# A change to a kernel

A Trainium2 kernel in Tile for eight cores. Each change is traced through the code before it is run; then its result is given, and at the end why.

## The reference

~~~python
import jax, jax.numpy as jnp
from jax import lax
import numpy as np
D_MODEL = 1024
BATCH = 1
SEQ = 1024
DEPTH = 1
CHUNK = 64
N_MEM = 256
HGRN_HEADS = 4
HGRN_DK = 128
HGRN_DV = 128
HGRN_QK = HGRN_HEADS * HGRN_DK
HGRN_WIDTH = HGRN_HEADS * HGRN_DV
SB_HEADS = 8
SB_HEAD_DIM = 64
SB_WIDTH = SB_HEADS * SB_HEAD_DIM
SB_BLOCK = 128
XATTN_HEADS = 4
XATTN_HEAD_DIM = D_MODEL // XATTN_HEADS
D_FF = ((8 * D_MODEL // 3 + 255) // 256) * 256
EPS = 1e-6
IN_SIZES = (HGRN_QK, HGRN_QK, HGRN_WIDTH, HGRN_WIDTH, SB_WIDTH, SB_WIDTH, SB_WIDTH)
IN_OFFSETS = tuple(int(v) for v in np.cumsum(IN_SIZES)[:-1])
D_IN = int(sum(IN_SIZES))
kernel_name = 'hybrid_hgrn2_stickbreaking_xattn_block'
def rms_norm(x, gain):
    xf = x.astype(jnp.float32)
    y = xf * lax.rsqrt(jnp.mean(xf * xf, axis=-1, keepdims=True) + EPS)
    return (y * gain.astype(jnp.float32)).astype(x.dtype)
def hgrn2_mixer(q, f_pre, i, g, lb, norm_gain):
    B, T, _ = q.shape
    nc = T // CHUNK
    f32 = jnp.float32
    lbf = lb.astype(f32)
    q = jax.nn.silu(q.astype(f32))
    f = lbf + (1.0 - lbf) * jax.nn.sigmoid(f_pre.astype(f32))
    k = 1.0 - f
    log_f = jnp.log(f)
    def to_chunks(t, d):
        return t.reshape(B, nc, CHUNK, HGRN_HEADS, d).transpose(1, 0, 3, 2, 4)
    qc = to_chunks(q, HGRN_DK)
    kc = to_chunks(k, HGRN_DK)
    lfc = to_chunks(log_f, HGRN_DK)
    vc = to_chunks(i.astype(f32), HGRN_DV)
    tri = jnp.tril(jnp.ones((CHUNK, CHUNK), dtype=bool))[:, :, None]
    def step(S, xs):
        q_c, k_c, lf_c, v_c = xs
        b = jnp.cumsum(lf_c, axis=-2)
        diff = b[:, :, :, None, :] - b[:, :, None, :, :]
        decay = jnp.where(tri, jnp.exp(jnp.where(tri, diff, 0.0)), 0.0)
        scores = jnp.einsum('bhtd,bhsd,bhtsd->bhts', q_c, k_c, decay)
        o = (jnp.einsum('bhts,bhsv->bhtv', scores, v_c)
             + jnp.einsum('bhtd,bhdv->bhtv', q_c * jnp.exp(b), S))
        b_last = b[:, :, -1:, :]
        S = (jnp.exp(b_last[:, :, 0, :])[..., None] * S
             + jnp.einsum('bhsd,bhsv->bhdv', k_c * jnp.exp(b_last - b), v_c))
        return S, o
    S0 = jnp.zeros((B, HGRN_HEADS, HGRN_DK, HGRN_DV), f32)
    _, o = lax.scan(step, S0, (qc, kc, lfc, vc))
    o = o.transpose(1, 0, 3, 2, 4).reshape(B, T, HGRN_HEADS, HGRN_DV)
    o = rms_norm(o, norm_gain.reshape(HGRN_HEADS, HGRN_DV)).reshape(B, T, HGRN_WIDTH)
    return (o * jax.nn.silu(g.astype(f32))).astype(g.dtype)
def stick_breaking_mixer(q, k, v):
    B, T, _ = q.shape
    f32 = jnp.float32
    nq = T // SB_BLOCK
    scale = SB_HEAD_DIM ** -0.5
    qh = q.astype(f32).reshape(B, T, SB_HEADS, SB_HEAD_DIM).transpose(0, 2, 1, 3)
    kh = k.astype(f32).reshape(B, T, SB_HEADS, SB_HEAD_DIM).transpose(0, 2, 1, 3)
    vh = v.astype(f32).reshape(B, T, SB_HEADS, SB_HEAD_DIM).transpose(0, 2, 1, 3)
    qb = qh.reshape(B, SB_HEADS, nq, SB_BLOCK, SB_HEAD_DIM).transpose(2, 0, 1, 3, 4)
    key_pos = jnp.arange(T)
    def block(args):
        q_blk, blk = args
        z = jnp.einsum('bhqd,bhkd->bhqk', q_blk, kh) * scale
        q_pos = blk * SB_BLOCK + jnp.arange(SB_BLOCK)
        causal = key_pos[None, :] < q_pos[:, None]
        log_rest = jnp.where(causal, jax.nn.log_sigmoid(-z), 0.0)
        between = lax.cumsum(log_rest, axis=3, reverse=True) - log_rest
        log_a = jax.nn.log_sigmoid(z) + between
        a = jnp.where(causal, jnp.exp(log_a), 0.0)
        return jnp.einsum('bhqk,bhkd->bhqd', a, vh)
    o = lax.map(block, (qb, jnp.arange(nq)))
    o = o.transpose(1, 0, 3, 2, 4).reshape(B, T, SB_WIDTH)
    return o.astype(q.dtype)
def cross_attention(h, m, w_q, w_kv, w_o):
    B, T, _ = h.shape
    f32 = jnp.float32
    q = (h @ w_q).reshape(B, T, XATTN_HEADS, XATTN_HEAD_DIM)
    k, v = jnp.split(m @ w_kv, 2, axis=-1)
    k = k.reshape(B, N_MEM, XATTN_HEADS, XATTN_HEAD_DIM)
    v = v.reshape(B, N_MEM, XATTN_HEADS, XATTN_HEAD_DIM)
    s = jnp.einsum('bthd,bnhd->bhtn', q.astype(f32), k.astype(f32)) * (XATTN_HEAD_DIM ** -0.5)
    p = jax.nn.softmax(s, axis=-1)
    o = jnp.einsum('bhtn,bnhd->bthd', p, v.astype(f32)).reshape(B, T, D_MODEL)
    return o.astype(h.dtype) @ w_o
def swiglu(h, w_in, w_out):
    gate, up = jnp.split(h @ w_in, 2, axis=-1)
    return (jax.nn.silu(gate) * up) @ w_out
def setup_float32(seed: int = 0) -> dict:
    key = jax.random.key(0)
    ks = jax.random.split(key, 20)
    def w(k, shape, fan_in):
        return jax.random.normal(k, shape, jnp.float32) * fan_in ** -0.5
    def gain(k, shape):
        return 1.0 + 0.02 * jax.random.normal(k, shape, jnp.float32)
    return dict(
        x=jax.random.normal(ks[0], (BATCH, SEQ, D_MODEL), jnp.float32),
        mem=jax.random.normal(ks[1], (BATCH, N_MEM, D_MODEL), jnp.float32),
        g_mix=gain(ks[2], (DEPTH, D_MODEL)),
        w_in=w(ks[3], (DEPTH, D_MODEL, D_IN), D_MODEL),
        lb_table=0.5 * jax.random.normal(ks[4], (DEPTH + 1, HGRN_QK), jnp.float32),
        g_hgrn=gain(ks[5], (DEPTH, HGRN_WIDTH)),
        w_gate=w(ks[6], (DEPTH, D_MODEL, 2 * D_MODEL), D_MODEL),
        w_proj_a=w(ks[7], (DEPTH, HGRN_WIDTH, D_MODEL), HGRN_WIDTH),
        w_proj_b=w(ks[8], (DEPTH, SB_WIDTH, D_MODEL), SB_WIDTH),
        w_out=w(ks[9], (DEPTH, D_MODEL, D_MODEL), D_MODEL),
        g_xattn=gain(ks[10], (DEPTH, D_MODEL)),
        g_mem=gain(ks[11], (DEPTH, D_MODEL)),
        w_xq=w(ks[12], (DEPTH, D_MODEL, D_MODEL), D_MODEL),
        w_xkv=w(ks[13], (DEPTH, D_MODEL, 2 * D_MODEL), D_MODEL),
        w_xo=w(ks[14], (DEPTH, D_MODEL, D_MODEL), D_MODEL),
        g_ffn=gain(ks[15], (DEPTH, D_MODEL)),
        w_ffn_in=w(ks[16], (DEPTH, D_MODEL, 2 * D_FF), D_MODEL),
        w_ffn_out=w(ks[17], (DEPTH, D_FF, D_MODEL), D_FF),
        g_final=gain(ks[18], (D_MODEL,)),
    )
def reference_float32(x, mem, g_mix, w_in, lb_table, g_hgrn, w_gate, w_proj_a, w_proj_b, w_out,
              g_xattn, g_mem, w_xq, w_xkv, w_xo, g_ffn, w_ffn_in, w_ffn_out, g_final):
    lb_all = jnp.cumsum(jax.nn.softmax(lb_table.astype(jnp.float32), axis=0), axis=0)
    for l in range(DEPTH):
        h = rms_norm(x, g_mix[l])
        q_a, f_a, i_a, o_a, q_b, k_b, v_b = jnp.split(h @ w_in[l], IN_OFFSETS, axis=-1)
        y_a = hgrn2_mixer(q_a, f_a, i_a, o_a, lb_all[l], g_hgrn[l])
        y_b = stick_breaking_mixer(q_b, k_b, v_b)
        gate_a, gate_b = jnp.split(jax.nn.sigmoid(h @ w_gate[l]), 2, axis=-1)
        merged = gate_a * (y_a @ w_proj_a[l]) + gate_b * (y_b @ w_proj_b[l])
        x = x + merged @ w_out[l]
        x = x + cross_attention(rms_norm(x, g_xattn[l]), rms_norm(mem, g_mem[l]),
                                w_xq[l], w_xkv[l], w_xo[l])
        x = x + swiglu(rms_norm(x, g_ffn[l]), w_ffn_in[l], w_ffn_out[l])
    return rms_norm(x, g_final)
_drawn_inputs = setup_float32
def setup_float32(seed=0):
    import zlib
    import numpy as np
    out = dict(_drawn_inputs(seed))
    spreads = {}
    factors = {'g_mix': 4.231,
     'lb_table': 2.915,
     'g_hgrn': 8.0,
     'g_xattn': 8.0,
     'g_mem': 8.0,
     'g_ffn': 14.431,
     'g_final': 8.453}
    for name, (base, spread) in spreads.items():
        noise = np.random.default_rng([zlib.crc32(name.encode()), seed]).standard_normal(out[name].shape)
        drawn = base * np.exp(spread * noise) if base else spread * noise
        out[name] = __import__('jax').numpy.asarray(drawn.astype(out[name].dtype))
    for name, factor in factors.items():
        out[name] = (out[name] * factor).astype(out[name].dtype)
    return out
def setup_inputs():
    return {k: jnp.asarray(v).astype(jnp.bfloat16) for k, v in setup_float32(0).items()}
def reference(**inputs):
    out = reference_float32(**{k: v.astype(jnp.float32) for k, v in inputs.items()})
    return jax.tree.map(lambda v: v.astype(jnp.bfloat16), out)
~~~

## The kernel

This version passes the check below. Parts that the changes do not touch are left out, as marked.

~~~python
import numpy as np
from concourse import mybir
import concourse.bass as bass
from concourse.libnrt import PhysicalAddress, get_dma_mask_from_physical, logical_to_physical_core_id
BF = mybir.dt.bfloat16
HF = mybir.dt.float16
F32 = mybir.dt.float32
U16 = mybir.dt.uint16
AF = mybir.ActivationFunctionType
ALU = mybir.AluOpType
AX = mybir.AxisListType
RG = [list(range(8))]
EPS = 1e-6
CORES = ("core_a", "core_b", "hbm")
def input_shard_spec():
    return {"w_gate": (None, None, CORES)}
def _consts():
    i = np.arange(128)
    eye = (i[:, None] == i[None, :]).astype(np.float32)
    later = -(i[:, None] >= i[None, :]).astype(np.float32)
    neg = -np.ones((128, 128), np.float32)
    pos = np.ones((128, 128), np.float32)
# ... lines 23 to 25 left out
    masks = []
# ... lines 27 to 32 left out
def kernel(tc, ins, outs):
# ... lines 34 to 36 left out
    V, S, G, T = nc.vector, nc.scalar, nc.gpsimd, nc.tensor
# ... lines 38 to 41 left out
    def load(out, in_, eng=None, depth=4):
        d = (eng or nc.sync).dma_start(out=out, in_=in_)
        if len(window) >= depth:
            tc.add_manual_dep(d.ins, window[-depth].ins.name, sync_dep, reason="prefetch window")
        window.append(d)
        return d
    def after(a, b):
        tc.add_manual_dep(a.ins, b.ins.name, order_dep, reason="order")
        return a
# ... lines 51 to 55 left out
    ):
        rot = tc.sbuf_pool(name="rot", bufs=2)
        rp = rot.__enter__()
        def bank():
            return pp.tile([128, 512], F32, name="bank", tag="bank")
        def zbank():
            return pq.tile([128, 512], F32, name="zbank", tag="z")
        tables = []
        def table(*prev):
            t = S.preload_act_table_set("natural_log_exp_and_others")
            for p in prev:
                after(t, p)
            tables.append(t)
        def after_table(a):
            return after(a, tables[-1])
        table()
        def at(name, shape, dt, off):
            return wp.tile(shape, dt, name=name, offset=off)
        def c4(ap):
            return ap.rearrange("p (c t) -> p c t", t=128)
        x_sb = []
        xin = ins["x"][0]
        wi = ins["w_in"][0].rearrange("(k p) n -> p k n", p=128)
        def load_x(j):
            t = at("x%d" % j, [128, 1024], BF, 2048 * j)
            x_sb.append(t)
            return load(t[:], xin[j * 128:(j + 1) * 128, :], depth=8)
        def load_rows(w, nm, step):
            v = ins[nm][0].rearrange("(k p) n -> p k n", p=128)
            for k in range(0, v.shape[1], step):
                load(w[:, k:k + step, :], v[:, k:k + step, :])
        cb = kp.tile([128, 768], HF, name="cb")
        ident, later, neg, _, strict, fill = (cb[:, i * 128:(i + 1) * 128] for i in range(6))
        idb = kp.tile([128, 128], BF, name="idb")
        gr = kp.tile([32, 128], BF, name="gr")
        lr = kp.tile([2, 128], BF, name="lr")
        oneb = kp.tile([128, 128], BF, name="oneb")
# ... lines 93 to 97 left out
        def load_gain(i):
            nm = ("g_mix", "g_xattn", "g_mem", "g_ffn")[i]
            nc.sync.dma_start(out=gr[8 * i:8 * i + 8, :], in_=ins[nm][0].rearrange("(k p) -> k p", p=128))
        pid = nc.partition_id()
# ... lines 102 to 121 left out
        ghb = kp.tile([128, 128], BF, name="ghb")
        load(ghb[:], ins["g_hgrn"][0:1, bass.ds(head * 128, 128)].to_broadcast([128, 128]))
        cm = kp.tile([128, 1024], U16, name="cm")
        load(cm[:], cm_d[:])
        eps = kp.tile([128, 1], F32, name="eps")
        V.memset(eps[:], EPS)
        ones32 = kp.tile([128, 128], F32, name="ones32")
        V.memset(ones32[:], 1.0)
        pos_t = kp.tile([128, 128], HF, name="pos_t")
        V.memset(pos_t[:], 1.0)
        pos = pos_t[:]
        zo = kp.tile([128, 2], F32, name="zo")
        V.memset(zo[:, 0:1], 0.0)
        V.memset(zo[:, 1:2], 1.0)
        jm = kp.tile([128, 1], F32, name="jm")
        V.tensor_copy(jm[:], zo[:, bass.ds(half, 1)])
        ss = kp.tile([128, 10], F32, name="ss")
        rs = kp.tile([128, 10], F32, name="rs")
        V.memset(ss[:], 0.0)
        gain = kp.tile([128, 34], F32, name="gain")
        g_mix, g_xat, g_mem, g_ffn = (gain[:, 8 * i:8 * i + 8] for i in range(4))
        lbm = kp.tile([128, 1], F32, name="lbm")
        lbe = kp.tile([128, 2], F32, name="lbe")
        lbs = kp.tile([128, 1], F32, name="lbs")
        lb2 = kp.tile([128, 2], F32, name="lb2")
        nom = kp.tile([128, 1], F32, name="nom")
        gx16 = kp.tile([128, 8], F32, name="gx16")
        rs_own = kp.tile([128, 4], F32, name="rs_own")
        lb0, lb1 = lb2[:, 0:1], lb2[:, 1:2]
        def exchange(dst, src, pattern, repeat=False, stream=None):
            with tc.collective(replica_groups=RG, shared_outs=[dst], sems=1, stream=stream) as cc:
                (recv,) = cc.sems
                kw = {"repeat": pattern} if repeat else {"rearrange": pattern}
                inc = cc.remote_dma_broadcast_einops(dst, src, remote_sem=recv, **kw)
                cc.wait_inc(recv, inc, acquire=[dst])
                return cc.last_trigger
        A2A = "R p S f -> S p R f"
        ALL = "R p f -> S p R f"
# ... lines 160 to 166 left out
        vv = at("vv", [128, 8, 64], HF, 76288)
        def scaled(dst, src, eng, g=None):
            g = g_mix if g is None else g
            return eng.tensor_tensor(dst, src, g.unsqueeze(2).to_broadcast(list(dst.shape)), op=ALU.mult)
        def turn(j):
            for g2 in range(2):
                tp = (pp if g2 else pq).tile([128, 4, 128], BF, name="tp", tag="bank" if g2 else "z")
                for k in range(4):
                    T.transpose(tp[:, k, :], x_sb[j][:, (g2 * 4 + k) * 128:(g2 * 4 + k + 1) * 128], idb[:])
                dst = hT[:, g2 * 4:g2 * 4 + 4, j * 128:(j + 1) * 128]
                if g2 == 0 or j in (5, 7):
                    V.tensor_copy(dst, tp[:])
                else:
                    S.activation(dst, tp[:], AF.Copy)
        gram = [None, None]
        def squares(j, eng):
            if eng is T:
                if j < 2:
                    gram[j] = pp.tile([128, 2, 128], F32, name="gram", tag="bank")
# ... lines 186 to 189 left out
                gd = rp.tile([128, 128], F32, name="gd", tag="sqc")
                V.scalar_tensor_tensor(gd[:], g_, 1.0, idb[:], op0=ALU.mult, op1=ALU.mult, accum_out=ss[:, j:j + 1])
            elif eng is S:
                sq = rp.tile([128, 1024], BF, name="sq", tag="hx")
                S.activation(sq[:], x_sb[j][:], AF.Square, accum_out=ss[:, j:j + 1])
            else:
                sq = rp.tile([128, 1024], BF, name="sqd", tag="sqd", bufs=1)
# ... lines 197 to 199 left out
        def rs_a(h4):
            c = slice(h4 * 4, h4 * 4 + 4)
            after_table(S.activation(rs[:, c], ss[:, c], AF.Ln, scale=1.0 / 1024, bias=eps[:]))
            r_ = S.activation(rs[:, c], rs[:, c], AF.Exp, scale=-0.5)
            dgs[h4] = rp.tile([128, 4, 128], HF, name="dg", tag="ma")
            V.tensor_tensor(dgs[h4][:], idb[:].unsqueeze(1).to_broadcast([128, 4, 128]),
                            rs[:, c].unsqueeze(2).to_broadcast([128, 4, 128]), op=ALU.mult)
            return r_
        def rs_b(h4):
            rb = bank()
            T.matmul(rb[:], pos, dgs[h4][:].rearrange("p a t -> p (a t)"), start=True, stop=True)
            S.activation(rsb[:, h4 * 512:h4 * 512 + 512], rb[:], AF.Copy)
        def sb_qk(hf):
            c = slice(hf * 512, hf * 512 + 512)
            qk = zbank()
            for k in range(8):
                T.matmul(qk[:], ws2[:, k, 0:128], hT[:, k, c], start=(k == 0), stop=(k == 7))
            return qk
        def qk_out(hf, qk):
            c = slice(hf * 512, hf * 512 + 512)
            V.scalar_tensor_tensor(qT[:, c], qk[0:64, :], 0.125, rsb[0:64, c], op0=ALU.mult, op1=ALU.mult)
            V.tensor_tensor(kT[:, c], qk[64:128, :], rsb[64:128, c], op=ALU.mult)
        def sb_v(hf):
            vb = zbank()
            for j in range(4):
                for k in range(8):
                    T.matmul(vb[:, j * 64:(j + 1) * 64], hT[:, k, (hf * 4 + j) * 128:(hf * 4 + j + 1) * 128],
                             ws2[:, k, 128:192], start=(k == 0), stop=(k == 7))
            return vb
        def v_out(hf, vb):
            V.tensor_tensor(vv[:, hf * 4:hf * 4 + 4, :], vb[:, 0:256].rearrange("p (j d) -> p j d", d=64),
                            rs[:, hf * 4:hf * 4 + 4].unsqueeze(2).to_broadcast([128, 4, 64]), op=ALU.mult)
        snd_g = kp.tile([128, 8, 2, 128], HF, name="snd_g", tag="x2")
        gbs = {}
        def gates(hf, i, k0=0, k1=8):
            gb = gbs[hf, i] = gbs.get((hf, i)) or bank()
            for k in range(k0, k1):
                T.matmul(gb[:], wg2[:, k, i * 128:(i + 1) * 128], hT[:, k, hf * 512:hf * 512 + 512],
                         start=(k == 0), stop=(k == 7))
        def gates_out(hf, i):
            S.activation(snd_g[:, hf * 4:hf * 4 + 4, i, :], c4(gbs[hf, i][:]), AF.Copy)
        EN = mybir.EngineType
# ... lines 242 to 246 left out
        gp = pq.tile([128, 34], BF, name="gp", tag="z")
# ... lines 248 to 300 left out
        fp, qp, ip = bank(), bank(), bank()
        def h_cols(dst, i):
            for k in range(8):
                T.matmul(dst[:], wh2[i][:, k, :], hT[:, k, bass.ds(half * 512, 512)], start=(k == 0), stop=(k == 7))
        def h_rows(dst, i):
            for c in range(4):
                h_rows_of(dst, i, c)
        def h_rows_of(dst, i, c):
            for k in range(8):
                T.matmul(dst[:, c * 128:(c + 1) * 128], hT[:, k, bass.ds(half * 512 + c * 128, 128)], wh2[i][:, k, :],
                         start=(k == 0), stop=(k == 7))
# ... lines 312 to 333 left out
        def soft(fn, *deps):
            for d_ in (last_rs, lbx):
                after(fn, d_)
            softs.append(fn)
        def piece(n):
            kb, hf, q0, q1 = order[n]
            W = q1 - q0
# ... lines 341 to 353 left out
        def running(n):
            kb, hf, q0, q1, W, diag, lbf, old = pieces[n]
            if old is None or kb == 0:
                return
            t = sums[n]
            o0 = old[1] - q0
            V.tensor_tensor(t[:, o0:W], lbf[:, o0:W], old[0][:], op=ALU.add)
            if o0:
                V.tensor_copy(t[:, 0:o0], lbf[:, 0:o0])
        sums = {}
        def piece_(n):
            piece(n)
            sums[n] = tot[order[n][1]][0] if order[n][0] > 0 else None
# ... lines 367 to 395 left out
        A = at("A", [128, 4, 128], HF, 12288)
# ... lines 397 to 406 left out
        def t_f32(name):
            if name == "dv0":
                return at(name, [128, 512], F32, 109056)
            if name == "dl":
                return at(name, [128, 512], F32, 102912)
            return wp.tile([128, 512], F32, name=name, tag="dl", bufs=3, offset=49152)
        def t_hf(name):
            return wp.tile([128, 512], HF, name=name, tag="el", bufs=5, offset=2048)
        dvs, evs, zts, sps = {}, {}, {}, {}
        MS = (64, 32, 16, 8, 4, 2, 1, 0)
        def pairs(ap, m):
            return c4(ap).rearrange("p c (n two m) -> p c n two m", two=2, m=m)
        def diffs(li, E):
            m = MS[li]
            dvs[li] = t_f32("dv" if li else "dv0")
            b5 = b[:].rearrange("p (n two m) -> p n two m", two=2, m=m)
            d5 = dvs[li][:].rearrange("p (n two m) -> p n two m", two=2, m=m)
            ref = b5[:, :, 0, m - 1:m].to_broadcast([128, 256 // m, m])
            E.tensor_tensor(d5[:, :, 0, :], ref, b5[:, :, 0, :], op=ALU.subtract)
            E.tensor_tensor(d5[:, :, 1, :], b5[:, :, 1, :], ref, op=ALU.subtract)
        def decays(li):
            evs[li] = t_hf("ev")
            after_table(S.activation(evs[li][:], dvs[li][:], AF.Exp))
        def operands(li):
            m = MS[li]
            zts[li] = wp.tile([128, 512], HF, name="zt", tag="zt", bufs=2, offset=13312)
            for i0, o in ((0, kh), (1, qh)):
                V.tensor_tensor(pairs(zts[li][:], m)[:, :, :, i0, :], pairs(evs[li][:], m)[:, :, :, i0, :],
                                o[:].rearrange("p c (n two m) -> p c n two m", two=2, m=m)[:, :, :, i0, :], op=ALU.mult)
        def level(li):
            sps[li] = bank()
            for c in range(4):
                cc_ = slice(c * 128, (c + 1) * 128)
                l_, r_ = (zts[li][:, cc_], zts[li][:, cc_]) if MS[li] else (kh[:, c, :], qh[:, c, :])
                T.matmul(sps[li][:, cc_], l_, r_, start=True, stop=True)
        def keep_level(li):
            if li < 2:
                m = MS[li]
                for r in range(0, 128, 2 * m):
                    S.copy(A[r:r + m, :, r + m:r + 2 * m], c4(sps[li][:])[r:r + m, :, r + m:r + 2 * m])
                return
            mk = cm[:, li * 128:(li + 1) * 128].unsqueeze(1).to_broadcast([128, 4, 128])
            V.copy_predicated(A[:], mk, c4(sps[li][:]))
# ... lines 450 to 453 left out
        def logits(n):
            kb, hf, q0, q1, W, diag, lbf, old = pieces[n]
            pz = pzs[n] = zbank()
            T.matmul(pz[:, 0:W], kT[:, kb * 128:(kb + 1) * 128], qT[:, q0:q1], start=True, stop=False)
            if old is not None:
                T.matmul(pz[:, old[1] - q0:W], neg, old[0][:], start=False, stop=False, skip_group_check=True)
            if diag:
                T.matmul(pz[:, 0:128], ident, fill, start=False, stop=False, skip_group_check=True)
            T.matmul(pz[:, 0:W], later, lbf[:], start=False, stop=True)
        def weights(n):
            W = pieces[n][4]
            aws[n] = wp.tile([128, 512], HF, name="aw", tag="aw", bufs=2, offset=119136)
            exps.append(after_table(S.activation(aws[n][:, 0:W], pzs[n][:, 0:W], AF.Exp)))
        def values(n):
            kb, hf, q0, q1, W, diag, lbf, old = pieces[n]
            T.matmul(oacc[hf][0:64, q0 - 512 * hf:q1 - 512 * hf], vv[:, kb, :], aws[n][:, 0:W],
                     start=first[hf], stop=(kb == 0), skip_group_check=True)
            first[hf] = False
# ... lines 472 to 508 left out
        tk2 = pp.tile([128, 4, 128], HF, name="tk2", tag="bank")
# ... lines 510 to 561 left out
        gate = kp.tile([128, 16, 128], HF, name="gate")
# ... lines 563 to 569 left out
        xT = kp.tile([128, 8, 128], BF, name="xT")
# ... lines 571 to 598 left out
        oss = kp.tile([128, 4], F32, name="oss")
        ors = kp.tile([128, 4], F32, name="ors")
        for c in range(4):
            osq = rp.tile([128, 128], BF, name="osq", tag="osq")
# ... lines 603 to 615 left out
        ty = pp.tile([128, 4, 128], HF, name="ty", tag="bank")
# ... lines 617 to 628 left out
        mT = kp.tile([128, 8, 256], BF, name="mT")
        for a in range(2):
            for g2 in range(2):
                tm = (pp if g2 else pq).tile([128, 4, 128], BF, name="tm", tag="bank" if g2 else "z")
# ... lines 633 to 635 left out
        for a in range(2):
            sq = rp.tile([128, 1024], BF, name="sq", tag="hx")
# ... lines 638 to 643 left out
        rs_row = kp.tile([128, 128], HF, name="rs_row")
        V.tensor_copy(rs_row[:], rsb[:, bass.ds(pid * 128, 128)])
        def gate_in(a):
            gv = gate[:, a * 8:a * 8 + 8, :]
            V.tensor_tensor(gv, gv, rs_row[:].unsqueeze(1).to_broadcast([128, 8, 128]), op=ALU.mult)
        dgm = rp.tile([128, 2, 128], HF, name="dgm", tag="ma")
# ... lines 650 to 663 left out
        rcv_yb = kp.tile([64, 8, 128], HF, name="rcv_yb", tag="t4")
        yb_sent = exchange(rcv_yb[:], snd_yb[:], A2A, stream="yb")
        yaT = kp.tile([128, 4, 128], HF, name="yaT")
# ... lines 667 to 674 left out
        def load_in(u, off):
            n = min(4, 22 - 4 * u)
            wi_ = at("f_in%d" % u, [128, 8, 2, n * 128], BF, off)
            st_ = 2 if u < 2 else 4
            for b_ in range(2):
                for k in range(0, 8, st_):
                    load(wi_[:, k:k + st_, b_, :], fv[:, k:k + st_, b_, u * 512:u * 512 + n * 128])
            ffn.append([n, wi_, None])
        def load_out(u, off):
            n = ffn[u][0]
            wo_ = ffn[u][2] = at("f_out%d" % u, [128, n, 1024], BF, off)
            for i in range(n):
                d = load(wo_[:, i, :], fo[:, 4 * u + i, :])
                if u == 0 and i == 0:
                    tc.add_manual_dep(d.ins, yb_sent.ins.name, sync_dep, reason="exchange first")
# ... lines 690 to 693 left out
        rsm = rp.tile([128, 256], F32, name="rsm", tag="sqc")
# ... lines 695 to 702 left out
        snd_kv = kp.tile([128, 512], HF, name="snd_kv")
# ... lines 704 to 707 left out
        def gate_on(a):
            gv = gate[:, a * 8:a * 8 + 8, :]
            sg = S.activation(gv, gv, AF.Sigmoid)
            after(sg, sig_table)
            return sg
# ... lines 713 to 715 left out
        ybT = kp.tile([128, 4, 128], HF, name="ybT")
# ... lines 717 to 732 left out
        mT2 = rp.tile([128, 8, 128], HF, name="mT2", tag="mT2", bufs=1)
        mb = rp.tile([128, 8, 128], HF, name="mb", tag="mb", bufs=1)
        for g2, sl, p in proj(w_pa, 4, yaT):
            V.tensor_tensor(mb[:, sl, :], p, gate[:, sl, :], op=ALU.mult)
        for g2, sl, p in proj(w_pb, 4, ybT):
            ma = rp.tile([128, 4, 128], HF, name="ma", tag="ma")
            V.tensor_tensor(ma[:], p, gate[:, 8 + g2 * 4:12 + g2 * 4, :], op=ALU.mult)
            V.tensor_tensor(mT2[:, sl, :], ma[:], mb[:, sl, :], op=ALU.add)
        for k in range(4, 8):
            V.tensor_scalar_mul(w_qv[:, k, :], w_q[:, k, :], gx16[:, k:k + 1])
# ... lines 743 to 745 left out
        class Norm:
            def __init__(self, column=False):
                self.ssp = zbank()
                self.n = 1 if column else 128
                self.rs = rp.tile([128, self.n], F32, name="rsc", tag="rsc%d" % self.n)
                self.sq = []
            def square(self, xs):
                sq = rp.tile([128, 4, 128], BF, name="sqc", tag="sqc")
                S.activation(sq[:], xs, AF.Square)
                self.sq.append(sq)
            def total(self):
                for i in range(8):
                    sq = self.sq[i // 4][:, i % 4, :]
                    l_, r_ = (sq, pos[:, 0:1]) if self.n == 1 else (pos, sq)
                    T.matmul(self.ssp[:, 0:self.n], l_, r_, start=(i == 0), stop=(i == 7))
                after_table(S.activation(self.rs[:], self.ssp[:, 0:self.n], AF.Ln, scale=1.0 / 1024, bias=eps[:]))
                after_table(S.activation(self.rs[:], self.rs[:], AF.Exp, scale=-0.5))
            def all(self, n):
                return self.rs[:].unsqueeze(1).to_broadcast([128, n, 128])
        def residual(src, old, oldg, g, x_, xg_, nrm):
            for g2, sl, p in src:
                for i in range(4):
                    n = g2 * 4 + i
                    V.scalar_tensor_tensor(xg_[:, n, :], p[:, i, :], g[:, n:n + 1], oldg[:, n, :], op0=ALU.mult, op1=ALU.add)
                V.tensor_tensor(x_[:, sl, :], p, old[:, sl, :], op=ALU.add)
                nrm.square(x_[:, sl, :])
        x1h = kp.tile([128, 8, 128], HF, name="x1h", tag="t2")
        n2 = Norm(True)
        for g2, sl, p in proj(w_o, 8, mT2):
            V.tensor_tensor(x1h[:, sl, :], p, xT[:, sl, :], op=ALU.add)
            n2.square(x1h[:, sl, :])
        x1f = kp.tile([128, 8, 128], F32, name="x1f", tag="xg")
        G.tensor_tensor(x1f[:], x1h[:], g_ffn.unsqueeze(2).to_broadcast([128, 8, 128]), op=ALU.mult)
        qx = at("qx", [128, 8, 128], HF, 4096)
        pr = rp.tile([128, 4, 256], HF, name="pr", tag="mT2", bufs=1)
        mx = kp.tile([128, 4], F32, name="mx")
        sm = kp.tile([128, 4], F32, name="sm")
        pT = kp.tile([128, 4, 2, 128], HF, name="pT", tag="t4")
        oT = at("oT", [128, 8, 128], HF, 6144)
        qbk = {}
        scs = []
        def part(bk, w, rhs, g2, kh_, ns=range(4)):
            for n in ns:
                for k in range(kh_ * 4, kh_ * 4 + 4):
                    T.matmul(bk[g2][:, n * 128:(n + 1) * 128], w[:, k, (g2 * 4 + n) * 128:(g2 * 4 + n + 1) * 128],
                             rhs[:, k, :], start=(k == 0 and n == 0), stop=(k == 7), skip_group_check=True)
        def q_out(hd):
            m_ = slice(hd * 2, hd * 2 + 2)
            (V.tensor_copy if hd % 2 else S.copy)(qx[:, m_, :], c4(qbk[hd][:])[:, 0:2, :])
        def query(hd, kh_):
            if kh_ == 0:
                qbk[hd] = zbank()
            for n in range(2):
                for k in range(kh_ * 4, kh_ * 4 + 4):
                    T.matmul(qbk[hd][:, n * 128:(n + 1) * 128], w_qv[:, k, (hd * 2 + n) * 128:(hd * 2 + n + 1) * 128],
                             x1h[:, k, :], start=(k == 0 and n == 0), stop=(k == 7), skip_group_check=True)
        def score(hd):
            scs.append((zbank if hd == 1 else bank)())
            sc = scs[hd][:, 0:256]
            for kk in range(2):
                T.matmul(sc, qx[:, 2 * hd + kk, :], kv[:, 2 * hd + kk, 0:256], start=(kk == 0), stop=(kk == 1))
        def divide(hd):
            h1 = slice(hd, hd + 1)
            V.reciprocal(sm[:, h1], sm[:, h1])
            V.tensor_scalar_mul(pr[:, hd, :], pr[:, hd, :], sm[:, h1])
        def turn_back(g2):
            tpp = pq.tile([128, 4, 128], HF, name="tpp", tag="z")
            for i in range(2):
                for nb in range(2):
                    T.transpose(tpp[:, i * 2 + nb, :], pr[:, g2 * 2 + i, nb * 128:(nb + 1) * 128], ident)
            (S.copy if g2 else V.tensor_copy)(pT[:, g2 * 2:g2 * 2 + 2, :, :].rearrange("p a b t -> p (a b) t"), tpp[:])
        def heads_out(g2):
            op4 = bank()
            for i in range(4):
                mm = g2 * 4 + i
                for nb in range(2):
                    T.matmul(op4[:, i * 128:(i + 1) * 128], kv[:, mm, 256 + nb * 128:384 + nb * 128], pT[:, mm // 2, nb, :],
                             start=(nb == 0), stop=(nb == 1))
            V.tensor_copy(oT[:, g2 * 4:g2 * 4 + 4, :], c4(op4[:]))
        def peak(hd):
            h1 = slice(hd, hd + 1)
            V.tensor_reduce(mx[:, h1], scs[hd][:, 0:256], axis=AX.X, op=ALU.max,
                            negate=True)
            V.tensor_scalar_mul(mx[:, h1], mx[:, h1], n2.rs[:])
        def spread(hd):
            h1 = slice(hd, hd + 1)
            after_table(S.activation(pr[:, hd, :], scs[hd][:, 0:256], AF.Exp, bias=mx[:, h1],
                                     scale=n2.rs[:], accum_out=sm[:, h1]))
        lo, hi = (0, 1), (2, 3)
        query(0, 0)
        query(1, 0)
        query(0, 1)
        q_out(0)
        query(1, 1)
        n2.total()
        score(0)
        q_out(1)
        peak(0)
        spread(0)
        query(2, 0)
        score(1)
        peak(1)
        spread(1)
        divide(0)
        query(2, 1)
        q_out(2)
        query(3, 0)
        score(2)
        divide(1)
        query(3, 1)
        turn_back(0)
        q_out(3)
        peak(2)
        spread(2)
        score(3)
        peak(3)
        spread(3)
        heads_out(0)
        divide(2)
        divide(3)
        load_in(2, 139264)
        load_out(2, 122880)
        xbk = [zbank(), zbank()]
        part(xbk, w_xo, oT, 0, 0)
        turn_back(1)
        part(xbk, w_xo, oT, 1, 0, (0, 1))
        heads_out(1)
        part(xbk, w_xo, oT, 1, 0, (2, 3))
        def xo_out():
            for g2 in range(2):
                part(xbk, w_xo, oT, g2, 1)
                yield g2, slice(g2 * 4, g2 * 4 + 4), c4(xbk[g2][:])
        load_in(3, 32768)
        load_out(3, 131072)
        load_in(4, 72192)
        x2g = kp.tile([128, 8, 128], HF, name="x2g")
        x2b = kp.tile([128, 8, 128], HF, name="x2b", tag="x2")
        n3 = Norm()
        residual(xo_out(), x1h, x1f, g_ffn, x2b, x2g, n3)
        load_in(5, 16384)
        load_out(4, 8192)
        load_out(5, 65536)
        gfb = kp.tile([128, 1024], BF, name="gfb")
        load(gfb[:], ins["g_final"][:].unsqueeze(0).to_broadcast([128, 1024]))
        h3 = kp.tile([128, 8, 128], HF, name="h3", tag="t4")
        yacc = [zbank(), zbank()]
        gbk, hids = {}, {}
        def f_in(u, steps):
            n, wi_, _ = ffn[u]
            if u not in gbk:
                gbk[u] = (bank(), zbank())
            for kk, bsel in steps:
                dst = gbk[u][bsel]
                for i in range(n):
                    for k in range(kk * 4, kk * 4 + 4):
                        T.matmul(dst[:, i * 128:(i + 1) * 128], wi_[:, k, bsel, i * 128:(i + 1) * 128],
                                 (x2g if u == 0 else h3)[:, k, :], start=(k == 0 and i == 0), stop=(k == 7),
                                 skip_group_check=True)
        def glu(u):
            w_ = ffn[u][0] * 128
            gb, ub = gbk[u]
            sl_ = rp.tile([128, 512], HF, name="silu", tag="silu")
            hids[u] = rp.tile([128, 512], BF, name="hid", tag="hid")
            if u == 0:
                gsc = rp.tile([128, 512], F32, name="gsc", tag="hx")
                usc = rp.tile([128, 512], F32, name="usc", tag="hx")
                V.tensor_tensor(c4(gsc[:]), c4(gb[:]), n3.all(4), op=ALU.mult)
                V.tensor_tensor(c4(usc[:]), c4(ub[:]), n3.all(4), op=ALU.mult)
                gb, ub = gsc, usc
            silu = S.activation(sl_[:, 0:w_], gb[:, 0:w_], AF.Silu)
            V.tensor_tensor(hids[u][:, 0:w_], sl_[:, 0:w_], ub[:, 0:w_], op=ALU.mult)
            return silu
        def f_out(u):
            n, _, wo_ = ffn[u]
            for c in range(2):
                for i in range(n):
                    T.matmul(yacc[c][:], hids[u][:, i * 128:(i + 1) * 128], wo_[:, i, c * 512:(c + 1) * 512],
                             start=False, stop=(u == 5 and i == n - 1), skip_group_check=True)
        f_in(0, ((0, 0), (0, 1), (1, 0)))
        n3.total()
        f_in(0, ((1, 1),))
        for g2 in range(2):
            sl = slice(g2 * 4, g2 * 4 + 4)
            V.tensor_tensor(h3[:, sl, :], x2g[:, sl, :], n3.all(4), op=ALU.mult)
        for k in range(8):
            T.matmul(yacc[k // 4][:, k % 4 * 128:(k % 4 + 1) * 128], x2b[:, k, :], ident, start=(k % 4 == 0), stop=False,
                     skip_group_check=True)
        glu(0)
        every = [wp.tile([128, 7, w_], BF, name="every%d" % c, offset=49152 + o_)
                 for c, (w_, o_) in enumerate(((256, 0), (256, 3584), (512, 7168)))]
        straight = ((0, 0), (1, 0), (0, 1), (1, 1))
        for u in range(1, 6):
            f_in(u, straight)
            last_silu = glu(u)
            f_out(u - 1)
        f_out(5)
        for e in every:
            G.memset(e[:], 0.0)
        table(last_silu)
        fss = kp.tile([128, 2], F32, name="fss")
        frs = kp.tile([128, 1], F32, name="frs")
        feps = kp.tile([128, 1], F32, name="feps")
        for c in range(2):
            fsq = rp.tile([128, 512], BF, name="fsq", tag="sqc")
            S.activation(fsq[:], yacc[c][:], AF.Square, accum_out=fss[:, c:c + 1])
        V.tensor_scalar(feps[:], fss[:, 0:1], 1.0 / 1024, EPS, op0=ALU.mult, op1=ALU.add)
        after_table(S.activation(frs[:], fss[:, 1:2], AF.Ln, scale=1.0 / 1024, bias=feps[:]))
        after_table(S.activation(frs[:], frs[:], AF.Exp, scale=-0.5))
        out_v = outs[0][0].rearrange("(r p) d -> p r d", p=128)
        yos, cols = [], [slice(0, 256), slice(256, 512), slice(512, 1024)]
        for c, cs in enumerate(cols):
            w_ = cs.stop - cs.start
            yo = kp.tile([128, w_], BF, name="yo%d" % c, tag="yo%d" % c)
            lo_ = cs.start % 512
            V.scalar_tensor_tensor(yo[:], yacc[cs.start // 512][:, lo_:lo_ + w_], frs[:], gfb[:, cs], op0=ALU.mult,
                                   op1=ALU.mult)
            yos.append(yo)
        with tc.collective(replica_groups=RG, shared_outs=[e[:] for e in every], sems=3, stream="out") as cc:
            for arm in tc.SwitchCoreId([mybir.EngineType.Pool]):
                rank = arm.logical % 8
                first_ = arm.logical - rank
                to = [logical_to_physical_core_id(first_ + r, arm.node_id_4, trn_type="TRN2") for r in range(8)]
                masks = [get_dma_mask_from_physical(to[r], to[0]) for r in range(8)]
                if rank:
                    pa = PhysicalAddress.from_phys(to[0])
                    for c in range(3):
                        cc.remote_dma(every[c][:, rank - 1, :], yos[c][:], remote_sem=cc.sems[c], pid=pa.pnc,
                                      routing_id=pa.rid, dma_engine_mask=masks[rank])
                else:
                    cc.wait_entry_barrier(synchronizes=[e[:] for e in every])
                    for c in range(3):
                        cc.wait_inc(cc.sems[c], sum(m.bit_count() for m in masks[1:]), acquire=[every[c][:]])
        for c in range(3):
            nc.sync.dma_start(out=out_v[:, 0, cols[c]], in_=yos[c][:])
        for c in range(3):
            nc.sync.dma_start(out=out_v[:, 1:8, cols[c]], in_=every[c][:])
        hand.__exit__(None, None, None)
        rot.__exit__(None, None, None)
~~~

## The check

Each version is built for the chip and then run in the instruction-level simulator with its race detector on. The run must end, and the outputs must be finite and agree with the reference within bounds. A version can fail by a data race, a semaphore race, a deadlock, NaN or inf, wrong values, a read of memory that it has not written, or a refusal by the build. The simulator fills memory that was never written with NaN and refuses most reads of bytes that still belong to an earlier tile. Tile gives a tile its slot at its first write; tiles of one tag take their slots in the order in which the code first writes them, while other ready work may be reordered; a deadlock over slots is found when the kernel is built.

## Change 1, to the kernel above

~~~diff
--- before.py
+++ after.py
@@ -791,7 +791,7 @@
                              rhs[:, k, :], start=(k == 0 and n == 0), stop=(k == 7), skip_group_check=True)
         def q_out(hd):
             m_ = slice(hd * 2, hd * 2 + 2)
-            (V.tensor_copy if hd % 2 else S.copy)(qx[:, m_, :], c4(qbk[hd][:])[:, 0:2, :])
+            (S.copy if hd == 3 else V.tensor_copy)(qx[:, m_, :], c4(qbk[hd][:])[:, 0:2, :])
         def query(hd, kh_):
             if kh_ == 0:
                 qbk[hd] = zbank()
@@ -813,7 +813,7 @@
             for i in range(2):
                 for nb in range(2):
                     T.transpose(tpp[:, i * 2 + nb, :], pr[:, g2 * 2 + i, nb * 128:(nb + 1) * 128], ident)
-            (S.copy if g2 else V.tensor_copy)(pT[:, g2 * 2:g2 * 2 + 2, :, :].rearrange("p a b t -> p (a b) t"), tpp[:])
+            (V.tensor_copy if g2 else S.copy)(pT[:, g2 * 2:g2 * 2 + 2, :, :].rearrange("p a b t -> p (a b) t"), tpp[:])
         def heads_out(g2):
             op4 = bank()
             for i in range(4):
@@ -821,7 +821,7 @@
                 for nb in range(2):
                     T.matmul(op4[:, i * 128:(i + 1) * 128], kv[:, mm, 256 + nb * 128:384 + nb * 128], pT[:, mm // 2, nb, :],
                              start=(nb == 0), stop=(nb == 1))
-            V.tensor_copy(oT[:, g2 * 4:g2 * 4 + 4, :], c4(op4[:]))
+            (V.tensor_copy if g2 else S.copy)(oT[:, g2 * 4:g2 * 4 + 4, :], c4(op4[:]))
         def peak(hd):
             h1 = slice(hd, hd + 1)
             V.tensor_reduce(mx[:, h1], scs[hd][:, 0:256], axis=AX.X, op=ALU.max,
@@ -836,29 +836,29 @@
         query(1, 0)
         query(0, 1)
         q_out(0)
+        n2.total()
         query(1, 1)
-        n2.total()
+        q_out(1)
         score(0)
-        q_out(1)
         peak(0)
         spread(0)
         query(2, 0)
         score(1)
         peak(1)
-        spread(1)
-        divide(0)
         query(2, 1)
         q_out(2)
+        spread(1)
         query(3, 0)
+        query(3, 1)
+        q_out(3)
+        divide(0)
+        divide(1)
         score(2)
-        divide(1)
-        query(3, 1)
         turn_back(0)
-        q_out(3)
         peak(2)
-        spread(2)
         score(3)
         peak(3)
+        spread(2)
         spread(3)
         heads_out(0)
         divide(2)
@@ -866,8 +866,8 @@
         load_in(2, 139264)
         load_out(2, 122880)
         xbk = [zbank(), zbank()]
+        turn_back(1)
         part(xbk, w_xo, oT, 0, 0)
-        turn_back(1)
         part(xbk, w_xo, oT, 1, 0, (0, 1))
         heads_out(1)
         part(xbk, w_xo, oT, 1, 0, (2, 3))
@@ -888,7 +888,8 @@
         gfb = kp.tile([128, 1024], BF, name="gfb")
         load(gfb[:], ins["g_final"][:].unsqueeze(0).to_broadcast([128, 1024]))
         h3 = kp.tile([128, 8, 128], HF, name="h3", tag="t4")
-        yacc = [zbank(), zbank()]
+        yacc = [zbank(), zbank(), zbank(), bank()]
+        cols = [slice(0, 512), slice(512, 768), slice(768, 896), slice(896, 1024)]
         gbk, hids = {}, {}
         def f_in(u, steps):
             n, wi_, _ = ffn[u]
@@ -905,7 +906,7 @@
             w_ = ffn[u][0] * 128
             gb, ub = gbk[u]
             sl_ = rp.tile([128, 512], HF, name="silu", tag="silu")
-            hids[u] = rp.tile([128, 512], BF, name="hid", tag="hid")
+            hids[u] = rp.tile([128, 512], BF, name="hid", tag="hid", bufs=3)
             if u == 0:
                 gsc = rp.tile([128, 512], F32, name="gsc", tag="hx")
                 usc = rp.tile([128, 512], F32, name="usc", tag="hx")
@@ -915,11 +916,12 @@
             silu = S.activation(sl_[:, 0:w_], gb[:, 0:w_], AF.Silu)
             V.tensor_tensor(hids[u][:, 0:w_], sl_[:, 0:w_], ub[:, 0:w_], op=ALU.mult)
             return silu
-        def f_out(u):
+        def f_out(u, cs=range(4)):
             n, _, wo_ = ffn[u]
-            for c in range(2):
+            for c in cs:
+                w_ = cols[c].stop - cols[c].start
                 for i in range(n):
-                    T.matmul(yacc[c][:], hids[u][:, i * 128:(i + 1) * 128], wo_[:, i, c * 512:(c + 1) * 512],
+                    T.matmul(yacc[c][:, 0:w_], hids[u][:, i * 128:(i + 1) * 128], wo_[:, i, cols[c]],
                              start=False, stop=(u == 5 and i == n - 1), skip_group_check=True)
         f_in(0, ((0, 0), (0, 1), (1, 0)))
         n3.total()
@@ -928,39 +930,42 @@
             sl = slice(g2 * 4, g2 * 4 + 4)
             V.tensor_tensor(h3[:, sl, :], x2g[:, sl, :], n3.all(4), op=ALU.mult)
         for k in range(8):
-            T.matmul(yacc[k // 4][:, k % 4 * 128:(k % 4 + 1) * 128], x2b[:, k, :], ident, start=(k % 4 == 0), stop=False,
-                     skip_group_check=True)
+            c = (0, 0, 0, 0, 1, 1, 2, 3)[k]
+            o_ = k * 128 - cols[c].start
+            T.matmul(yacc[c][:, o_:o_ + 128], x2b[:, k, :], ident, start=(o_ == 0), stop=False, skip_group_check=True)
         glu(0)
-        every = [wp.tile([128, 7, w_], BF, name="every%d" % c, offset=49152 + o_)
-                 for c, (w_, o_) in enumerate(((256, 0), (256, 3584), (512, 7168)))]
+        every = at("every", [128, 7, 1032], U16, 49152)
+        G.memset(every[:], 0)
         straight = ((0, 0), (1, 0), (0, 1), (1, 1))
+        late = 3
         for u in range(1, 6):
             f_in(u, straight)
             last_silu = glu(u)
-            f_out(u - 1)
-        f_out(5)
-        for e in every:
-            G.memset(e[:], 0.0)
+            if u <= late:
+                f_out(u - 1)
         table(last_silu)
-        fss = kp.tile([128, 2], F32, name="fss")
-        frs = kp.tile([128, 1], F32, name="frs")
-        feps = kp.tile([128, 1], F32, name="feps")
-        for c in range(2):
+        pay = [at("pay%d" % i, [128, w_], U16, 113152 + o_) for i, (w_, o_) in enumerate(((512, 0), (256, 1024), (264, 1536)))]
+        psum = pay[2][:, 256:264].bitcast(F32)
+        def leave(c):
+            w_ = cols[c].stop - cols[c].start
             fsq = rp.tile([128, 512], BF, name="fsq", tag="sqc")
-            S.activation(fsq[:], yacc[c][:], AF.Square, accum_out=fss[:, c:c + 1])
-        V.tensor_scalar(feps[:], fss[:, 0:1], 1.0 / 1024, EPS, op0=ALU.mult, op1=ALU.add)
-        after_table(S.activation(frs[:], fss[:, 1:2], AF.Ln, scale=1.0 / 1024, bias=feps[:]))
-        after_table(S.activation(frs[:], frs[:], AF.Exp, scale=-0.5))
+            S.activation(fsq[:, 0:w_], yacc[c][:, 0:w_], AF.Square, accum_out=psum[:, c:c + 1])
+            dst = (pay[2][:, 128:256] if c == 3 else pay[c][:, 0:w_]).bitcast(HF)
+            V.tensor_tensor(dst, yacc[c][:, 0:w_], gfb[:, cols[c]], op=ALU.mult)
+        for c in range(4):
+            for u in range(late, 6):
+                f_out(u, (c,))
+            leave(c)
+        ftot = kp.tile([128, 8], F32, name="ftot")
+        frs = kp.tile([128, 8], F32, name="frs")
         out_v = outs[0][0].rearrange("(r p) d -> p r d", p=128)
-        yos, cols = [], [slice(0, 256), slice(256, 512), slice(512, 1024)]
-        for c, cs in enumerate(cols):
-            w_ = cs.stop - cs.start
-            yo = kp.tile([128, w_], BF, name="yo%d" % c, tag="yo%d" % c)
-            lo_ = cs.start % 512
-            V.scalar_tensor_tensor(yo[:], yacc[cs.start // 512][:, lo_:lo_ + w_], frs[:], gfb[:, cs], op0=ALU.mult,
-                                   op1=ALU.mult)
-            yos.append(yo)
-        with tc.collective(replica_groups=RG, shared_outs=[e[:] for e in every], sems=3, stream="out") as cc:
+        yof = at("yof", [128, 8, 1024], BF, 88576)
+        def scales(c, src):
+            V.tensor_reduce(ftot[:, c], src, axis=AX.X, op=ALU.add)
+            after_table(S.activation(frs[:, c], ftot[:, c], AF.Ln, scale=1.0 / 1024, bias=eps[:]))
+            after_table(S.activation(frs[:, c], frs[:, c], AF.Exp, scale=-0.5))
+        with tc.collective(replica_groups=RG, shared_outs=[every[:]], sems=1, stream="out") as cc:
+            (recv,) = cc.sems
             for arm in tc.SwitchCoreId([mybir.EngineType.Pool]):
                 rank = arm.logical % 8
                 first_ = arm.logical - rank
@@ -968,16 +973,23 @@
                 masks = [get_dma_mask_from_physical(to[r], to[0]) for r in range(8)]
                 if rank:
                     pa = PhysicalAddress.from_phys(to[0])
-                    for c in range(3):
-                        cc.remote_dma(every[c][:, rank - 1, :], yos[c][:], remote_sem=cc.sems[c], pid=pa.pnc,
+                    for c, (a, b_) in enumerate(((0, 512), (512, 768), (768, 1032))):
+                        cc.remote_dma(every[:, rank - 1, a:b_], pay[c][:], remote_sem=recv, pid=pa.pnc,
                                       routing_id=pa.rid, dma_engine_mask=masks[rank])
                 else:
-                    cc.wait_entry_barrier(synchronizes=[e[:] for e in every])
-                    for c in range(3):
-                        cc.wait_inc(cc.sems[c], sum(m.bit_count() for m in masks[1:]), acquire=[every[c][:]])
-        for c in range(3):
-            nc.sync.dma_start(out=out_v[:, 0, cols[c]], in_=yos[c][:])
-        for c in range(3):
-            nc.sync.dma_start(out=out_v[:, 1:8, cols[c]], in_=every[c][:])
+                    cc.wait_entry_barrier(synchronizes=[every[:]])
+                    cc.wait_inc(recv, 3 * sum(m.bit_count() for m in masks[1:]), acquire=[every[:]])
+        scales(slice(0, 1), psum)
+        for c, (a, b_) in enumerate(((0, 512), (512, 768), (768, 1024))):
+            V.tensor_scalar_mul(yof[:, 0, a:b_], pay[c][:, 0:b_ - a].bitcast(HF), frs[:, 0:1])
+        nc.sync.dma_start(out=out_v[:, 0, :], in_=yof[:, 0, :])
+        scales(slice(1, 8), every[:, :, 1024:1032].bitcast(F32))
+        for r in range(1, 8):
+            if r in (2, 5):
+                S.activation(yof[:, r, :], every[:, r - 1, 0:1024].bitcast(HF), AF.Copy, scale=frs[:, r:r + 1])
+            else:
+                V.tensor_scalar_mul(yof[:, r, :], every[:, r - 1, 0:1024].bitcast(HF), frs[:, r:r + 1])
+        for r in (1, 3, 2, 4, 6, 5, 7):
+            nc.sync.dma_start(out=out_v[:, r, :], in_=yof[:, r, :])
         hand.__exit__(None, None, None)
         rot.__exit__(None, None, None)
~~~

### Trace

1. The hunks in order:
 - `q_out`, `turn_back` and `heads_out` swap V and S for copies out of PSUM (`qx`, `pT`, `oT`).
 - The attention calls are reordered; `turn_back(1)` goes before the first `part`.
 - `yacc` becomes three z tiles and one bank tile, with `cols` 512/256/128/128.
 - `hid` gets `bufs=3`; `f_out` takes a column list.
 - The identity matmuls are remapped.
 - `every` is one U16 tile [128,7,1032] at 49152, cleared early.
 - `f_out` for u=3..5 is deferred and done per column group; `leave` fills `pay` and `psum`.
 - The collective uses one semaphore; core 0 now normalises all rows into `yof`.

2. Copies. Each moves PSUM to SBUF on V or S, and both may read PSUM. `tpp` is HF, and reads of any dtype are allowed. The destinations are SBUF, so the PSUM write rule does not apply.

3. Attention order. Does every reader follow its writer?
 - `n2.total()` is written before `peak(0)`, which reads `n2.rs`.
 - `q_out(1)` precedes `score(1)`, and `q_out(2)` and `q_out(3)` precede `score(2)` and `score(3)`.
 - `spread(0)` and `spread(1)` precede `divide(0)` and `divide(1)`, which precede `turn_back(0)`. `spread(2)` and `spread(3)` precede their divides, and then `turn_back(1)`.
 - `score(3)` is written before `spread(2)`, so two bank-tag score tiles live together, with nothing in `score(3)` needing `spread(2)`.

4. z slots here. First writes run qbk0, qbk1, n2.ssp, qbk2, scs1, qbk3, tpp0, the same order as before. The waits for the slots of scs1 and qbk3 are met by work earlier in the code. Afterwards come tpp1, xbk0, xbk1. tpp1 needs only `pr`, and its copy frees it. No slot waits on later work.

5. z slots in the feed-forward. First writes: gbk0's z, n3.ssp, yacc0, yacc1, yacc2, gbk1's z. The three yacc tiles stay to the end, so a fourth slot is needed for gbk1. With four:
 - gbk0 and ssp hold two, and yacc0 and yacc1 take two.
 - yacc2 takes ssp's slot after the Ln in `n3.total()`.
 - gbk1 takes gbk0's after `glu(0)`, which does not depend on yacc.
 - Middle trip: gbk3 waits for `glu(2)`.

 With three z slots gbk1 could never start, a deadlock. The pool sizes are in lines left out. On the bank tag, yacc3 holds one and gbk rotates on the others. This point stays a residual doubt.

6. yacc contents.
 - k=0..3 go to c=0 at offsets 0,128,256,384; k=4,5 to c=1 at 0,128; k=6 to c=2 at 0; k=7 to c=3 at 0. `start` is set only at offset 0, once per bank. By the Trainium skill's page on PSUM that clears the bank's bits, and the later matmul at another column overwrites and then accumulates.
 - `f_out` writes `0:w_` with `wo_[:, i, cols[c]]`, widths equal. All columns accumulate onto the residual. Each c has a separate bank, so reading c=0 while TensorE writes c=1 does not collide.

7. Deferred `f_out`. The loop does f_out(0), (1), (2) at u=1, 2, 3. hids 3, 4 and 5 are then live together, three slots; hid 5 takes hid 2's slot, freed by f_out(2) in trip 3. The final loop runs u=3,4,5 for each c, so every u is added once. The out weights sit at 131072, 8192 and 65536.

8. Does `every` overlap live weights? It takes 7*1032*2 = 14448 bytes, 49152 to 63600, below f_out5 at 65536 and above f_in3, which ends at 49152. If units 0 or 1 sat there (offsets left out), the memset, now written before `f_in(1)`, would wait for that tile's release; nothing on TensorE waits for the memset, so no cycle forms.

9. `pay`: 1024, 512 and 528 bytes from 113152 to 115216. `psum` starts at 115200, four-byte aligned, 8 U16 = 4 F32. `leave` writes column c of `psum` for c=0..3 and HF data to pay0, pay1, pay2[0:128] and pay2[128:256]. Every byte sent is therefore written. Both S and V read `yacc[c]`, a same-bank pair that Tile orders.

10. Range in HF. The payload is `yacc * gfb` before normalising. A hidden value near 100 and unit-variance scaling give y of order 100, with tails of several hundred. With a gain near 8.5 that is a few thousand, against 65504. Rounding of 2^-11 is finer than the BF output.

11. Collective. Three DMAs per sender all raise `recv`; the wait is `3 * sum(m.bit_count() ...)`, three times the old per-semaphore count. Could it pass early? It asks for the full total from all seven senders, so no subset suffices, which meets the Trainium skill's warning on DMAs sharing a semaphore. Destination slices 0:512, 512:768 and 768:1032 have widths 512, 256 and 264, equal to `pay`. The collective's `shared_outs=[every[:]]` still puts the memset before remote writes.

12. Tail. `scales(slice(0,1), psum)` reduces [128,4] to [128,1]; the second reduces [128,7,4] to [128,7] in `ftot[:, 1:8]`. The row pitch is 1032, even, and 1024 is even, so the F32 view is whole. Sums are F32. Ln takes `scale=1/1024` and `eps`, giving mean plus EPS. Row r uses `every[:, r-1]` and `frs[:, r]`, consistent. On cores other than 0 `every` is zero, so Ln(1e-6) is finite and the product is zero.

13. `S.activation(..., AF.Copy, scale=frs[:, r:r+1])`: scale may be a per-partition pointer by the Trainium skill's ScalarE page. `tensor_scalar_mul` takes HF in and an F32 [P,1] scalar. `yof` spans 88576 to 104960, clear of `pay` and of f_in4, which ends at 88576. All eight rows are written before their DMAs; r in (1,3,2,4,6,5,7) plus 0 covers the output.

14. Table. `table(last_silu)` precedes Ln and Exp through `after_table`. Square and Copy lack that edge; the shipped sets carry cheap functions as filler, and Square stood without it already.

15. Forecast: a pass. The riskiest new access is core 0's read of `every`, data and sums together, closed by `cc.wait_inc(recv, 3 * sum(...), acquire=[every[:]])`. The remaining risk is a z pool of only three slots, which would deadlock at build.

Verdict before the run: it passes the check (chance of passing: 77 in 100).

### Result

The version passed the check.

## Why change 1 passed

A near version produced NaN or inf:

~~~text
concourse.bass_interp.WorkerFailure: Worker process crashed during simulation: 2 (exit code 1), 6 (exit code 1), 7 (exit code 1)
Worker 2 raised bass_rust.NonfiniteError: pay2_2068 has 14 nan elements, 0.04142992424242424%
(The other workers' errors are in this exception's `raised`, and on stderr.)
~~~

From that version to this one:

~~~diff
--- before.py
+++ after.py
@@ -935,6 +935,6 @@
             T.matmul(yacc[c][:, o_:o_ + 128], x2b[:, k, :], ident, start=(o_ == 0), stop=False, skip_group_check=True)
         glu(0)
-        every = at("every", [128, 7, 1032], HF, 49152)
-        G.memset(every[:], 0.0)
+        every = at("every", [128, 7, 1032], U16, 49152)
+        G.memset(every[:], 0)
         straight = ((0, 0), (1, 0), (0, 1), (1, 1))
         late = 3
@@ -945,5 +945,5 @@
                 f_out(u - 1)
         table(last_silu)
-        pay = [at("pay%d" % i, [128, w_], HF, 113152 + o_) for i, (w_, o_) in enumerate(((512, 0), (256, 1024), (264, 1536)))]
+        pay = [at("pay%d" % i, [128, w_], U16, 113152 + o_) for i, (w_, o_) in enumerate(((512, 0), (256, 1024), (264, 1536)))]
         psum = pay[2][:, 256:264].bitcast(F32)
         def leave(c):
@@ -951,5 +951,5 @@
             fsq = rp.tile([128, 512], BF, name="fsq", tag="sqc")
             S.activation(fsq[:, 0:w_], yacc[c][:, 0:w_], AF.Square, accum_out=psum[:, c:c + 1])
-            dst = pay[min(c, 2)][:, 128:256] if c == 3 else pay[c][:, 0:w_]
+            dst = (pay[2][:, 128:256] if c == 3 else pay[c][:, 0:w_]).bitcast(HF)
             V.tensor_tensor(dst, yacc[c][:, 0:w_], gfb[:, cols[c]], op=ALU.mult)
         for c in range(4):
@@ -982,12 +982,12 @@
         scales(slice(0, 1), psum)
         for c, (a, b_) in enumerate(((0, 512), (512, 768), (768, 1024))):
-            V.tensor_scalar_mul(yof[:, 0, a:b_], pay[c][:, 0:b_ - a], frs[:, 0:1])
+            V.tensor_scalar_mul(yof[:, 0, a:b_], pay[c][:, 0:b_ - a].bitcast(HF), frs[:, 0:1])
         nc.sync.dma_start(out=out_v[:, 0, :], in_=yof[:, 0, :])
         scales(slice(1, 8), every[:, :, 1024:1032].bitcast(F32))
         for r in range(1, 8):
             if r in (2, 5):
-                S.activation(yof[:, r, :], every[:, r - 1, 0:1024], AF.Copy, scale=frs[:, r:r + 1])
+                S.activation(yof[:, r, :], every[:, r - 1, 0:1024].bitcast(HF), AF.Copy, scale=frs[:, r:r + 1])
             else:
-                V.tensor_scalar_mul(yof[:, r, :], every[:, r - 1, 0:1024], frs[:, r:r + 1])
+                V.tensor_scalar_mul(yof[:, r, :], every[:, r - 1, 0:1024].bitcast(HF), frs[:, r:r + 1])
         for r in (1, 3, 2, 4, 6, 5, 7):
             nc.sync.dma_start(out=out_v[:, r, :], in_=yof[:, r, :])
~~~

The easiest break is the payload's mixed content. `pay[2]` carries 256 half-float columns and, in 256:264, four F32 square sums through `psum = pay[2][:, 256:264].bitcast(F32)`.

The near version declared `pay` and `every` as HF. The low 16 bits of an F32 sum are arbitrary mantissa bits; read as HF, about 1 in 32 has an all-ones exponent. There are 128*4 = 512 such halves, so about 16 NaNs are expected. The message counts 14, and 14 of 128*264 = 33792 elements is the printed 0.0414%. High halves could look like NaN only for enormous sums. So the bytes were written and right; reading them through a half-float view, here the tile's declared type with no bitcast, made them NaN. The operation is likely the `remote_dma` of `pay[2]`, since the three crashed workers are all senders; the message names only the tile.

Here `pay` and `every` are U16, which has no NaN, and each arithmetic use restores the type: `.bitcast(HF)` on `dst` and on the reads into `yof`, `bitcast(F32)` for the sums. The rule that applies here is a finiteness test on an operand as it is read, in the dtype of the view through which it is read; `pay[c][:]` in the `remote_dma` takes no bitcast, so there that is the declared dtype. The message itself names only the tile and its NaN count.

Arrival is held by `acquire=[every[:]]`: core 0's later reads wait for the full count.

On a chip. No chip run of this version is shown, and a pass in the simulator leaves that open.

The trace in hindsight. The forecast was right. Steps 9, 11 and 12 carried it: all of `pay` written, the count over all seven senders, and aligned F32 views. None asked why the container is U16, so the risk shown by the near version was not closed; on the payload, step 9 goes no further than "Every byte sent is therefore written".

Recounted: 14448 bytes for `every`, 115200 for `psum`, 104960 for the end of `yof`. Steps 5 and 8 leaned on left-out lines (pool sizes, offsets of units 0 and 1), and step 10's range was an estimate. The pass rules out a three-slot z pool, a blocking overlap under `every` and a half-float overflow on these inputs.

To carry over. When a change packs raw F32 bits into a buffer that is sent between cores, check the dtype of the view through which each instruction or DMA reads it, at both ends, as well as its bytes: in the simulator a read of such bits through a half-float view can be refused as NaN, while a read through an integer view is not. The declared dtype decides only where the read takes no bitcast.
